# A change to a kernel

A Trainium2 kernel in raw Bass. Each change is traced through the code before it is run; then its result is given, and at the end why.

## The inputs

From the reference program:

~~~python
D_MODEL = 1024
BATCH = 1
SEQ = 4096
DEPTH = 1
DEC_BATCH = 1
DEC_SEQ = 64
PAST_LEN = 4096
CHUNK = 64
RET_HEADS = 4
RET_DK = D_MODEL // 8
RET_DV = D_MODEL // 8
RET_WIDTH = RET_HEADS * RET_DV
ATT_HEAD_DIM = 64
ATT_Q_HEADS = (D_MODEL // 2) // ATT_HEAD_DIM
ATT_KV_HEADS = 2
ATT_GROUP = ATT_Q_HEADS // ATT_KV_HEADS
ATT_WIDTH = ATT_Q_HEADS * ATT_HEAD_DIM
WINDOW = 128
MIX_WIDTH = RET_WIDTH + ATT_WIDTH
IN_WIDTH = (2 * RET_HEADS * RET_DK + RET_HEADS * RET_DV + RET_WIDTH
            + ATT_WIDTH + 2 * ATT_KV_HEADS * ATT_HEAD_DIM + ATT_WIDTH)
ROPE_BASE = 10000.0
NORM_EPS = 1e-6
GN_EPS = 1e-5
kernel_name = "hymba_retention_swa_sink_stream_step"
_drawn_inputs = setup_inputs
def setup_inputs(seed: int = 0) -> dict:
    key = jax.random.key(seed)
    ks = jax.random.split(key, 16)
    f = jnp.float32
    D = D_MODEL
    x_prompt = jax.random.normal(ks[0], (BATCH, SEQ, D), f)
    x_sample = jax.random.normal(ks[1], (DEC_BATCH, DEC_SEQ, D), f)
    c_prompt = jax.random.normal(ks[2], (BATCH, D), f)
    c_sample = jax.random.normal(ks[3], (DEC_BATCH, D), f)
    state_ret = 0.5 * jax.random.normal(ks[4], (DEPTH, DEC_BATCH, RET_HEADS, RET_DK, RET_DV), f)
    cache_k = jax.random.normal(ks[5], (DEPTH, DEC_BATCH, WINDOW, ATT_KV_HEADS, ATT_HEAD_DIM), f)
    cache_v = jax.random.normal(ks[6], (DEPTH, DEC_BATCH, WINDOW, ATT_KV_HEADS, ATT_HEAD_DIM), f)
    norm_g = 1.0 + 0.02 * jax.random.normal(ks[7], (DEPTH, D), f)
    w_ada = 0.5 * jax.random.normal(ks[8], (DEPTH, D, 3 * D), f) * D ** -0.5
    b_ada = 0.01 * jax.random.normal(ks[9], (DEPTH, 3 * D), f)
    w_in = jax.random.normal(ks[10], (DEPTH, D, IN_WIDTH), f) * D ** -0.5
    sink = 0.5 * jax.random.normal(ks[11], (DEPTH, ATT_Q_HEADS), f)
    w_out = jax.random.normal(ks[12], (DEPTH, MIX_WIDTH, D), f) * MIX_WIDTH ** -0.5
    final_g = 1.0 + 0.02 * jax.random.normal(ks[13], (D,), f)
    return {"x_prompt": x_prompt, "x_sample": x_sample, "c_prompt": c_prompt, "c_sample": c_sample,
            "state_ret": state_ret, "cache_k": cache_k, "cache_v": cache_v,
            "norm_g": norm_g, "w_ada": w_ada, "b_ada": b_ada, "w_in": w_in, "sink": sink,
            "w_out": w_out, "final_g": final_g}
def setup_inputs(seed=0):
    import zlib
    import numpy as np
    out = dict(_drawn_inputs(seed))
    spreads = {}
    factors = {'sink': 38.765, 'final_g': 7.524}
    for name, (base, spread) in spreads.items():
        noise = np.random.default_rng([zlib.crc32(name.encode()), seed]).standard_normal(out[name].shape)
        drawn = base * np.exp(spread * noise) if base else spread * noise
        out[name] = __import__('jax').numpy.asarray(drawn.astype(out[name].dtype))
    for name, factor in factors.items():
        out[name] = (out[name] * factor).astype(out[name].dtype)
    return out
~~~

## The kernel

This version passes the check below. Parts that the changes do not touch are left out, as marked.

~~~python
import itertools
from contextlib import ExitStack
import concourse.bass as bass
from concourse import mybir
F32 = mybir.dt.float32
F32R = mybir.dt.float32r
ALU = mybir.AluOpType
ACT = mybir.ActivationFunctionType
P = 128
D = 1024
KC = D // P
SEQ = 4096
NT = SEQ // P
SAMPLE = NT
HALF = P // 2
COLS = 512
# ... lines 17 to 28 left out
def build_program(nc, x_prompt, x_sample, c_prompt, c_sample, state_ret, cache_k, cache_v, norm_g, w_ada,
                  b_ada, w_in, sink, w_out, final_g, rope_tab, ident_tab, decay_tab, qdec_tab, vdec_tab,
                  y_prompt, y_sample, ret_prompt, k_prompt, v_prompt, ret_sample, k_sample,
                  v_sample, xn_dram, q_dram, k_dram, aqk_dram, p_dram, g_dram,
                  h_dram, yr_dram, gate_dram):
    ctx = ExitStack()
    with ctx:
        def sb(name, shape, dt=F32, where=ctx):
            return where.enter_context(nc.sbuf_tensor(name, shape, dt))
        def sem(name):
            return ctx.enter_context(nc.semaphore(name))
# ... lines 40 to 44 left out
        xt0 = sb("xt0", [P, D])
# ... lines 46 to 49 left out
        meansq = small[:, 10:11]
        rstd = small[:, 11:12]
        gn_var = small[:, 12:16]
        gn_rstd = small[:, 16:20]
        norm_eps = small[:, 20:21]
        gn_eps = small[:, 21:25]
        zero = small[:, 25:26]
        ssq_last = small[:, 26:27]
        phase_a = ExitStack()
        stage23 = sb("stage23", [P, 2, 2048], F32, phase_a)
        stage01 = sb("stage01", [P, 2, 2048], F32, phase_a)
        hh1 = sb("hh1", [P, KC, P], F32R, phase_a)
        hl1 = sb("hl1", [P, KC, P], F32R, phase_a)
        xn = sb("xn", [P, D], F32, phase_a)
# ... lines 64 to 80 stand in the diff
        vdec = tiny_a[:, 0:4]
        gn_stats = tiny_a[:, 4:28].rearrange("p (h s) -> p h s", h=RH)
        gn_mv = tiny_a[:, 28:36].rearrange("p (h s) -> p h s", h=RH)
        c_in = tiny_a[:, 36:52].rearrange("p (c k) -> p c k", c=2)
        c_th = tiny_a[:, 52:68].rearrange("p (c k) -> p c k", c=2)
        c_silu = tiny_a[:, 68:84].rearrange("p (k c) -> p k c", c=2)
        g_col = tiny_a[:, 84:92]
        h_scale = tiny_a[:, 108:124].rearrange("p (k c) -> p k c", c=2)
        h_shift = tiny_a[:, 124:140].rearrange("p (k c) -> p k c", c=2)
        mod_rows = s_t
        c_wide = k_t[:, 0:KC * 32].rearrange("p (k c) -> p k c", k=KC)
        bias_rows = sb("bias_rows", [P, COLS], F32, phase_a)
        phase_a.close()
        wkvh = sb("wkvh", [P, KC, KV], F32R)
# ... lines 95 to 102 left out
        v_rows = [sb(f"v_row{u}", [P, P]) for u in range(2)]
# ... lines 104 to 112 left out
        fin_g = sb("fin_g", [P, D])
        xt1 = sb("xt1", [P, D])
        old_k = sb("old_k", [P, 2, P])
        old_keys = old_k[:, 0]
        old_keys_t = old_k[:, 1]
        tiny_b = sb("tiny_b", [P, 80])
        neg_sink = tiny_b[:, 0:8]
        s_max = tiny_b[:, 8:16]
        s_bias = tiny_b[:, 16:24]
        sink_arg = tiny_b[:, 24:32]
        sums = tiny_b[:, 32:56].rearrange("p (n s) -> p n s", s=3)
        den = tiny_b[:, 56:64]
        rden = tiny_b[:, 64:72]
        sinks = tiny_b[:, 72:80]
# ... lines 127 to 133 stand in the diff
        x_banks = (xb0, xb1), (qs_b, ky_b)
        hf_first = [hf, xp[:, :].rearrange("p (k r) -> p k r", k=KC)]
# ... lines 136 to 142 stand in the diff
        mod_cols, x_evacuated, h1_front = (sem(n) for n in ("mod_cols", "x_evacuated", "h1_front"))
        w_hi_done, w_lo_done, gate_rows, gate_stored, b_rows_loaded = (
            sem(n) for n in ("w_hi_done", "w_lo_done", "gate_rows", "gate_stored", "b_rows_loaded"))
        x_loaded, rope_loaded, h_stored, yr_stored = (sem(n) for n in ("x_loaded", "rope_loaded", "h_stored", "yr_stored"))
        ssq_done, rstd_mean, rstd_done, xn_done, x_transposed, h_done, hi_done, lo_done = (
            sem(n) for n in ("ssq_done", "rstd_mean", "rstd_done", "xn_done", "x_transposed", "h_done", "hi_done", "lo_done"))
        za_ready = sem("za_ready")
        zq_read, q_done, qt_done, zk_read, k_done, k_transposed, kt_done = (
            sem(n) for n in ("zq_read", "q_done", "qt_done", "zk_read", "k_done", "k_transposed", "kt_done"))
        q_mul, k_mul = sem("q_mul"), sem("k_mul")
        vdec_done, v_done, rg_tanh, rg_done, s_ready, st_done, out_ready, upd_ready, state_done = (
            sem(n) for n in ("vdec_done", "v_done", "rg_tanh", "rg_done", "s_ready", "st_done", "out_ready",
                             "upd_ready", "state_done"))
        gn_stat_done, gn_mv_done, gn_var_done, gn_rstd_done, gn_done, yr_done = (
            sem(n) for n in ("gn_stat_done", "gn_mv_done", "gn_var_done", "gn_rstd_done", "gn_done", "yr_done"))
        state_out, wide_set = sem("state_out"), sem("wide_set")
        rows_cleared, h_front, hi_front, lo_front = sem("rows_cleared"), sem("h_front"), sem("hi_front"), sem("lo_front")
        fixed_loaded, out_tab_loaded, last_yr_loaded, hb_loaded, yr_loaded, cache_loaded, newer_loaded, older_v_loaded, kv_out = (
            sem(n) for n in ("fixed_loaded", "out_tab_loaded", "last_yr_loaded", "hb_loaded", "yr_loaded", "cache_loaded", "newer_loaded",
                             "older_v_loaded", "kv_out"))
        xb_loaded = [sem(f"xb{u}_loaded") for u in range(2)]
        y_stored = [sem(f"y{u}_stored") for u in range(2)]
        b_set, b_split, bh_hi, zb_ready = (sem(n) for n in ("b_set", "b_split", "bh_hi", "zb_ready"))
        kv_done, aq_done, qk_turned, keys_set, v_shifted, old_turned = (
            sem(n) for n in ("kv_done", "aq_done", "qk_turned", "keys_set", "v_shifted", "old_turned"))
        aqk_stored, aqk_loaded, g_stored, g_loaded = (
            sem(n) for n in ("aqk_stored", "aqk_loaded", "g_stored", "g_loaded"))
        p_stored = [sem(f"p{half}_stored") for half in range(2)]
        p_loaded = [sem(f"p{half}_loaded") for half in range(2)]
        sb_ready, max_done, bias_done, sarg_done, exp_done, pt_done, pv_ready = (
            sem(n) for n in ("sb_ready", "max_done", "bias_done", "sarg_done", "exp_done", "pt_done", "pv_ready"))
        ag_tanh, ag_done, den_done, rden_done, gate_scaled, gate_turned, ya_done, ya_hi, ya_lo = (
            sem(n) for n in ("ag_tanh", "ag_done", "den_done", "rden_done", "gate_scaled", "gate_turned", "ya_done",
                             "ya_hi", "ya_lo"))
        outer_weighed, banks_swapped = sem("outer_weighed"), sem("banks_swapped")
# ... lines 178 to 183 stand in the diff
        fsq_last_done = sem("fsq_last_done")
        fsq0_done, fsq_done, fsum_done, fmean_done, frstd_done, fin_done = (
            sem(n) for n in ("fsq0_done", "fsq_done", "fsum_done", "fmean_done", "frstd_done", "fin_done"))
        block = ctx.enter_context(nc.Block())
        def wait(eng, s, value):
            if not (isinstance(value, int) and value <= 0):
                eng.wait_ge(s, value)
        def phase_a_over(eng):
            eng.wait_ge(yr_done, SAMPLE + 1)
            eng.wait_ge(yr_stored, 16 * (SAMPLE + 1))
            eng.wait_ge(state_out, 32)
        def heads(ap, n=RH):
            return ap.rearrange("p (h d) -> p h d", h=n)
        w_in_k = w_in.rearrange("(k p) n -> p k n", p=P)
        w_out_k = w_out.rearrange("(k p) n -> p k n", p=P)
        w_out_a = [w_out[COLS + g * KV:COLS + (g + 1) * KV, :].rearrange("(j d) n -> d j n", d=HD) for g in range(2)]
        w_ada_k = w_ada.rearrange("(p k) n -> p k n", k=KC)
        w_ada_h = w_ada_k[:, :, 0:2 * D].rearrange("p k (m h c) -> p k m h c", m=2, h=2)
        ada_halves = [[("ada", [w_ada_h[:, k, :, h, :] for k in (2 * s, 2 * s + 1)]) for s in range(4)] for h in range(2)]
        w_halves = [[("w", w_in_k[:, 4 * h:4 * h + 4, off:off + COLS], g, 4 * h)
                     for g, off in enumerate((OFF_RQ, OFF_RK, OFF_RV, OFF_RG))] for h in range(2)]
        pieces = ada_halves[0] + w_halves[0][0:2] + ada_halves[1] + w_halves[0][2:4] + w_halves[1]
        FIRST_ADA, FIRST_W = ((0, 1, 2, 3), (6, 7, 8, 9)), ((4, 5, 10, 11), (12, 13, 14, 15))
        FIRST_GATE = len(pieces)
        pieces += [("gate", w_ada_k[:, 2 * s:2 * s + 2, 2 * D:3 * D]) for s in range(4)]
        N_EARLY = len(pieces)
        pieces += [("kv", w_in_k[:, :, OFF_KV:OFF_KV + KV])]
        pieces += [("w", w_in_k[:, 4 * s:4 * s + 4, off:off + COLS], g, 4 * s)
                   for g, off in ((0, OFF_AQ), (1, OFF_AG)) for s in range(2)]
# ... lines 213 to 221 stand in the diff
        split_pieces = [n for n, p in enumerate(pieces) if p[0] in ("w", "kv")]
        split_no = {n: i for i, n in enumerate(split_pieces)}
        ada_no = {n: i for i, n in enumerate(n for n, p in enumerate(pieces) if p[0] in ("ada", "gate"))}
        def stage_view(n):
            ap = stages[slot_of[n]]
            if pieces[n][0] == "ada":
                return ap.rearrange("p (k m c) -> p k m c", k=2, m=2)
            width = {"w": COLS, "gate": D, "kv": KV}[pieces[n][0]]
            return ap.rearrange("p (k n) -> p k n", n=width)
        def wait_piece_used(eng, n):
            if n in split_no:
                eng.wait_ge(w_lo_done, split_no[n] + 1)
            else:
                eng.wait_ge(ada_used, ada_no[n] + 1)
        def load_piece(eng, n):
            before = [m for m in range(n) if slot_of[m] == slot_of[n]]
            if before:
                wait_piece_used(eng, before[-1])
            if pieces[n][0] == "ada":
                for kk, src in enumerate(pieces[n][1]):
                    eng.dma_start(stage_view(n)[:, kk], src).then_inc(stage_loaded[slot_of[n]], 16)
            elif isinstance(pieces[n][1], list):
                for g, src in enumerate(pieces[n][1]):
                    eng.dma_start(stage_view(n)[g * HD:(g + 1) * HD], src).then_inc(stage_loaded[slot_of[n]], 16)
            else:
                eng.dma_start(stage_view(n), pieces[n][1]).then_inc(stage_loaded[slot_of[n]], 16)
        def arrived(eng, n):
            eng.wait_ge(stage_loaded[slot_of[n]], 16 * turn_of[n])
# ... lines 250 to 254 left out
        def free_of_phase_a(eng, n):
            if n > N_EARLY:
                eng.wait_ge(za_ready, 4 * SAMPLE + pieces[n][2] + 1)
# ... lines 258 to 265 left out
        B_KV, B_Q, B_GATE, B_OUT, B_OUT_LATE = N_EARLY, N_EARLY + 1, N_EARLY + 3, N_EARLY + 5, N_EARLY + 7
# ... lines 267 to 305 left out
        def static(i):
            return isinstance(i, int)
        def z_bank(i, t, g):
            if static(i) and t <= 1:
                return ((za0, za1, xb0, qs_b), (ky_b, xb1, za0, za1))[t][g]
            return (za0, za1)[g % 2]
# ... lines 312 to 318 left out
        def _(sp):
            for c, src in enumerate((c_prompt, c_sample)):
                sp.dma_start(c_in[:, c, :], src.rearrange("b (p k) -> (b p) k", k=KC)).then_inc(c_loaded, 16)
            sp.dma_start(ident[:, :], ident_tab).then_inc(c_loaded, 16)
            sp.dma_start(xt0[:, :], x_prompt[0:P, :]).then_inc(x_loaded, 16)
            for n in range(4):
                load_piece(sp, n)
            sp.wait_ge(rows_cleared, 1)
            for j in range(4):
                first = (j // 2) * D + (j % 2) * KV
                for h in range(2):
                    sp.dma_start(bias_rows[32 * j:32 * j + 2, h * KV:(h + 1) * KV],
                                 b_ada[:, first + h * COLS:first + h * COLS + KV].partition_broadcast(2)).then_inc(mod_loaded, 16)
            for j in range(2):
                for h in range(2):
# ... lines 334 to 340 stand in the diff
            sp.dma_start(decay[:, :], decay_tab).then_inc(tab_loaded, 16)
            sp.dma_start(qdec[:, :], qdec_tab.partition_broadcast(P)).then_inc(tab_loaded, 16)
# ... lines 343 to 348 stand in the diff
                                 src.rearrange("(i r) (k j c) -> r k i j c", r=32, j=4, c=32)[:, :, :, j, :]
                                 ).then_inc(loaded, 16)
            def slot(i, u):
                t = 2 * i + u
                if static(i) and t == SAMPLE:
                    for n in range(B_GATE, B_OUT):
                        load_piece(sp, n)
# ... lines 356 to 376 stand in the diff
                    wait(sp, q_done, t + 1)
                    sp.dma_start(q_dram[t], q_row[:, :]).then_inc(q_stored, 16)
                    wait(sp, q_stored, 16 * t)
                    load_blocks(q_row, q_dram[t], q_loaded)
                if static(i) and t + 2 == SAMPLE:
                    sp.wait_ge(b_set, 1)
                    sp.dma_start(xt0[HALF:P, :], x_sample).then_inc(x_loaded, 16)
                if not static(i) or t + 1 <= SAMPLE:
# ... lines 385 to 390 stand in the diff
                    sp.wait_ge(b_split, 1)
                    sp.dma_start(hf[:, :, :].rearrange("p k r -> p (k r)"), h_dram[1]).then_inc(hb_loaded, 16)
                if not static(i) or t >= 1:
                    wait(sp, yr_done, t)
                    sp.dma_start(yr_dram[t - 1], r_out[:, :]).then_inc(yr_stored, 16)
                if not pe_turns(i, t) and (not static(i) or t < SAMPLE):
                    wait(sp, k_done, t + 1)
                    sp.dma_start(k_dram[t], k_row[:, :]).then_inc(k_stored, 16)
                    wait(sp, k_stored, 16 * t)
                    wait(sp, x_turned, t)
                    load_blocks(k_in, k_dram[t], k_loaded)
                if static(i) and t < 4:
                    load_piece(sp, FIRST_GATE + t)
# ... lines 404 to 425 left out
            sp.dma_start(ret_sample.rearrange("h k v -> k h v"), heads(state_s[:, :])).then_inc(state_out, 16)
# ... lines 427 to 460 left out
            load_blocks(yr_in, yr_dram[0], yr_loaded)
            def slot_b(i, u):
# ... lines 463 to 507 left out
                if not static(i) or 2 <= t <= SAMPLE:
                    wait(sp, yr_turned, t - 1)
                    load_blocks(yr_in, yr_dram[t - 1], yr_loaded)
                if static(i) and t == SAMPLE:
                    sp.wait_ge(b_split, SAMPLE + 1)
                    load_blocks(hf_flat, yr_dram[t], last_yr_loaded)
                if mid:
# ... lines 515 to 520 left out
                    else:
                        sp.dma_start(xts[1 - u][:, :], x_prompt[bass.ts(t - 1, P), :]).then_inc(xb_loaded[1 - u], 16)
# ... lines 523 to 535 left out
        def _(pool):
# ... lines 537 to 543 left out
            def prep(i, u):
# ... lines 545 to 548 left out
                wait(pool, xn_done, t)
                nc.gpsimd.tensor_tensor(rstd, meansq, neg_half[:, 0:1], ALU.pow).then_inc(rstd_done, 1)
            def slot(i, u):
# ... lines 552 to 560 left out
                if static(i) and t == NT - 2:
                    pool.wait_ge(xn_done, NT)
                    nc.gpsimd.memset(xt0[0:HALF, :], 0.0).then_inc(b_set, 1)
# ... lines 564 to 569 left out
            def slot_b(i, u):
# ... lines 571 to 581 left out
                        pool.wait_ge(fsum_done, t - 1)
                    wait(pool, fin_done, t - 3)
                    nc.gpsimd.tensor_tensor(rstd, meansq, neg_half[:, 0:1], ALU.pow).then_inc(frstd_done, 1)
                if static(i) and t == SAMPLE + 1:
                    pool.wait_ge(y_stored[0], 16 * (NT // 2))
                    nc.gpsimd.memset(xt0[0:HALF, :], 0.0).then_inc(b_set, 1)
                if not static(i) or 1 <= t < SAMPLE:
                    wait(pool, pv_ready, t)
                    nc.gpsimd.tensor_tensor(v_prev[:, :], (old_keys_t if static(i) and t == 1 else v_rows[1 - u])[:, :], zero.to_broadcast([P, P]),
                                            ALU.add).then_inc(v_shifted, 1)
            phase_tiles(pool, slot_b, SAMPLE + 3, lead=2)
        @block.scalar
        def _(act):
            act.wait_ge(c_loaded, 48)
# ... lines 596 to 602 stand in the diff
                x = xp if static(i) and t == 1 else xt0
                nc.scalar.activation(xn[:, :], x[:, :], ACT.Square, scale=D ** -0.5, accum_out=ssq[:, 0:1]).then_inc(ssq_done, 1)
            def evacuate(t):
                act.wait_ge(x_transposed, t + 1)
                for half in range(2):
                    last = nc.scalar.activation(hf_first[t][:, 4 * half:4 * half + 4, :].rearrange("p k r -> p (k r)"),
                                                x_banks[t][half][:, :], ACT.Copy)
                last.then_inc(x_evacuated, 1)
            def modulate_second(half):
                act.wait_ge(mod_ready, half + 1)
                act.wait_ge(x_evacuated, 2)
                for k in range(4 * half, 4 * half + 4):
                    last = nc.scalar.activation(hf_first[1][:, k, :], hf_first[1][:, k, :], ACT.Identity,
                                                bias=h_shift[:, k, 0:1], scale=h_scale[:, k, 0:1])
# ... lines 617 to 620 left out
            def modulate(i, u, sample=False):
                t = 2 * i + u
                wait(act, x_turned, t - 1)
                wait(act, h_stored, 16 * t)
                wait(act, lo_done, t)
                c, lo = (1, HALF) if sample else (0, 0)
                if sample:
                    nc.scalar.activation(hf[:, :, 0:HALF], heads(xn[:, :], KC)[:, :, 0:HALF], ACT.Copy)
                for k in range(KC):
                    src = xn[:, k * P + lo:(k + 1) * P]
                    last = nc.scalar.activation(hf[:, k, lo:P], src, ACT.Identity, bias=h_shift[:, k, c:c + 1],
                                                scale=h_scale[:, k, c:c + 1])
                last.then_inc(h_done, 1)
            def split_hb(i, u):
                t = 2 * i + u
                wait(act, hb_loaded, 16 * (t + 1))
                if static(i) and t == 0:
                    act.wait_ge(za_ready, 4 * (SAMPLE + 1))
                if static(i) and t == 1:
                    act.wait_ge(out_ready, SAMPLE + 1)
# ... lines 641 to 659 stand in the diff
                    nc.scalar.activation(v_row[:, :], z_bank(i, t, 2)[:, :], ACT.Copy).then_inc(v_done, 1)
                if static(i) and t == SAMPLE + 1:
                    split_hb(0, 0)
                    for n in range(B_OUT, B_OUT_LATE):
                        split_hi(act, n)
                if front:
                    if pe_turns(i, t):
# ... lines 667 to 675 stand in the diff
            square(0, 1)
            split_hi(act, FIRST_W[0][1])
            evacuate(1)
            modulate_second(0)
            for n in FIRST_W[0][2:4] + FIRST_W[1][0:2]:
                split_hi(act, n)
# ... lines 682 to 687 stand in the diff
            def softmax(i, u, half):
                t = 2 * i + u
                n = 2 * t + half + 1
                wait(act, bias_done, n)
                wait(act, pt_done, n - 2)
                p_out = p_in[:, half].rearrange("p b (g k c) -> p b g k c", g=2, k=3)
                for g in range(2):
                    scores_g = s_banks[2 * half + g]
                    for c in range(2):
                        m = 4 * half + 2 * g + c
                        whole, part = 2 * c * P, P + c * HALF
                        nc.scalar.activation(p_out[:, :, g, 2 * c, :],
                                             scores_g[:, whole:whole + P].rearrange("p (b c) -> p b c", b=4), ACT.Exp,
                                             bias=s_bias[:, m:m + 1], scale=SCORE_SCALE, accum_out=sums[:, m, 0:1])
                        nc.scalar.activation(p_out[:, 2 * c:2 * c + 2, g, 1, :],
                                             scores_g[:, part:part + HALF].rearrange("p (b c) -> p b c", b=2), ACT.Exp,
                                             bias=s_bias[:, m:m + 1], scale=SCORE_SCALE, accum_out=sums[:, m, 1:2])
# ... lines 705 to 723 left out
            def gate_tanh(i, u):
# ... lines 725 to 727 left out
                for g in range(2):
                    cols = slice(g * KV, (g + 1) * KV)
                    last = nc.scalar.activation(blocked(a_gates[u][:, cols]), by_blocks(ag_bank(i, t)[:, cols]), ACT.Tanh, scale=0.5)
# ... lines 731 to 765 left out
            def slot_b(i, u):
# ... lines 767 to 776 left out
                def squares_of_row():
# ... lines 778 to 780 left out
                    nc.scalar.activation(squares[:, 0:COLS], xr[:, 0:COLS], ACT.Square, scale=D ** -0.5, accum_out=ssq[:, 0:1]).then_inc(fsq0_done, 1)
                    wait(act, x1_added, t - 2)
                    wait(act, fsq0_done, t - 2)
                    if static(i) and t - 3 == SAMPLE:
                        for n, (sums_of, done) in enumerate(((ssq[:, 1:2], fsq_done), (ssq_last, fsq_last_done))):
                            row = slice(COLS + n * KV, COLS + (n + 1) * KV)
                            act.wait_ge(x1_added, t - 2 + n)
                            nc.scalar.activation(squares[:, row], xr[:, row], ACT.Square, scale=D ** -0.5, accum_out=sums_of).then_inc(done, 1)
                    else:
                        nc.scalar.activation(squares[:, COLS:D], xr[:, COLS:D], ACT.Square, scale=D ** -0.5, accum_out=ssq[:, 1:2]).then_inc(fsq_done, 1)
# ... lines 791 to 820 left out
        def _(dve):
# ... lines 822 to 830 left out
            def normalise(i, u):
                t = 2 * i + u
                wait(dve, rstd_done, t + 1)
                x = xp if static(i) and t == 1 else xt0
                V.tensor_scalar(xn[:, :], x[:, :], rstd, None, ALU.mult).then_inc(xn_done, 1)
            def turn_x(i, u):
                t = 2 * i + u
                wait(dve, xp_loaded, 4 * 16 * (t - 1))
                V.transpose(xn[:, :], xp[:, :]).then_inc(x_turned, 1)
            def split_h(i, u):
                t = 2 * i + u
                wait(dve, h_done, t + 1)
                wait(dve, za_ready, 4 * (t - 1))
                V.tensor_copy(hhs[u][:, :, :], hf[:, :, :]).then_inc(hi_done, 1)
                wait(dve, hi_done, t + 1)
                V.tensor_tensor(hls[u][:, :, :], hf[:, :, :], hhs[u][:, :, :].bitcast(F32), ALU.subtract).then_inc(lo_done, 1)
# ... lines 847 to 861 left out
            def rotate_queries(i, t):
                wait(dve, za_ready, 4 * t + 1)
# ... lines 864 to 868 left out
                rotate(t, z_bank(i, t, 0), q_row, zq_read, q_mul, q_done, swap_of(i, t))
            def rotate_keys(i, t):
                wait(dve, za_ready, 4 * t + 2)
                wait(dve, upd_ready, t)
                wait(dve, q_done, t + 1)
                rotate(t, z_bank(i, t, 1), k_row, zk_read, k_mul, k_done, swap_of(i, t))
            def decay_values(i, t):
                wait(dve, za_ready, 4 * t + 3)
                V.tensor_tensor(heads(v_dec[:, :]), heads(z_bank(i, t, 2)[:, :]), vdec.unsqueeze(2).to_broadcast([P, RH, DK]),
                                ALU.mult).then_inc(vdec_done, 1)
            def gate_values(i, t):
                wait(dve, rg_tanh, t + 1)
                V.scalar_tensor_tensor(r_gate[:, :], r_gate[:, :], 1.0, z_bank(i, t, 3)[:, :], ALU.add, ALU.mult).then_inc(rg_done, 1)
            def slot(i, u):
                t = 2 * i + u
                front = not static(i) or t <= SAMPLE
                back = not static(i) or t >= 1
                nxt = (i + (u + 1) // 2, (u + 1) % 2)
                more = not static(i) or t + 1 <= SAMPLE
                if static(i) and t == 0:
                    return
                if not static(i) or 2 <= t <= SAMPLE:
# ... lines 891 to 897 stand in the diff
                    wait(dve, out_ready, t - 1)
# ... lines 899 to 904 stand in the diff
                if static(i) and t == SAMPLE + 1:
                    split_hb(0, 0)
                if back:
                    wait(dve, out_ready, t)
                    wait(dve, gn_mv_done, t - 1)
                    for h in range(RH):
                        last = V.bn_stats(gn_stats[:, h, :], out_b[:, h * DK:(h + 1) * DK])
                    last.then_inc(gn_stat_done, 1)
                    wait(dve, gn_stat_done, t)
                    wait(dve, gn_var_done, t - 1)
                    wait(dve, upd_ready, t)
                    st = state_s if static(i) and t - 1 == SAMPLE else state
                    for h in range(RH):
                        cols = slice(h * DK, (h + 1) * DK)
                        last = V.scalar_tensor_tensor(st[:, cols], st[:, cols], GAMMA[h] ** P, upd_b[:, cols], ALU.mult, ALU.add)
                    last.then_inc(state_done, 1)
# ... lines 921 to 927 stand in the diff
                    wait(dve, yr_stored, 16 * (t - 1))
                    for h in range(RH):
                        cols = slice(h * DK, (h + 1) * DK)
                        last = V.tensor_scalar(r_out[:, cols], out_b[:, cols], gn_mv[:, h, 0:1], gn_rstd[:, h:h + 1],
                                               ALU.subtract, ALU.mult)
                    last.then_inc(gn_done, 1)
                    wait(dve, gn_done, t)
                    wait(dve, rg_done, t)
                    V.scalar_tensor_tensor(r_out[:, :], r_out[:, :], 0.5, r_gate[:, :], ALU.mult, ALU.mult).then_inc(yr_done, 1)
                if front:
                    rotate_keys(i, t)
                    wait(dve, out_ready, t)
                    if pe_turns(i, t):
                        wait(dve, q_turned, t + 1)
                        V.tensor_tensor(q_t[:, :], turned_banks(t)[0][:, :], qdec[:, :], ALU.mult).then_inc(qt_done, 1)
                    else:
                        wait(dve, q_loaded, 4 * 16 * t)
                        V.transpose(q_t[:, :], q_row[:, :]).then_inc(q_turned, 1)
                        wait(dve, q_turned, t + 1)
                        V.tensor_tensor(q_t[:, :], q_t[:, :], qdec[:, :], ALU.mult).then_inc(qt_done, 1)
                if static(i) and t == NT - 2:
                    split_lo(dve, B_KV)
                if more:
                    split_h(*nxt)
                if front:
                    decay_values(i, t)
# ... lines 954 to 956 left out
                    gate_values(i, t)
# ... lines 958 to 991 left out
            def split_half(t, h):
                ks = slice(4 * h, 4 * h + 4)
                hi_sem, lo_sem = ((hi_front, lo_front), (hi_done, lo_done))[h]
# ... lines 995 to 998 left out
            normalise(0, 0)
# ... lines 1000 to 1002 left out
            split_lo(dve, FIRST_W[0][0])
            normalise(0, 1)
            split_lo(dve, FIRST_W[0][1])
            dve.wait_ge(h1_front, 1)
            split_half(1, 0)
            modulation(1)
            for n in FIRST_W[0][2:4]:
                split_lo(dve, n)
            modulate_first(1)
            split_half(0, 1)
            for n in FIRST_W[1][0:3]:
                split_lo(dve, n)
            rotate_queries(0, 0)
            split_lo(dve, FIRST_W[1][3])
# ... lines 1017 to 1027 stand in the diff
                                GAMMA[h] ** -HALF, None, ALU.mult)
            phase_tiles(dve, slot, SAMPLE + 1, lead=3)
            dve.wait_ge(out_ready, SAMPLE + 1)
            def row_max(i, u, half):
                t = 2 * i + u
                n = 2 * t + half + 1
                wait(dve, sb_ready, n)
                wait(dve, sarg_done, n - 1)
                for g in range(2):
                    if static(i) and t == 0:
                        for outside in (slice(0, P), slice(3 * HALF, 4 * HALF)):
                            V.tensor_scalar(s_banks[2 * half + g][:, outside], s_banks[2 * half + g][:, outside], 0.0, MASKED,
                                            ALU.mult, ALU.add).then_inc(first_masked, 1)
                        dve.wait_ge(first_masked, 4 * half + 2 * g + 2)
# ... lines 1042 to 1186 left out
            def slot_b(i, u):
# ... lines 1188 to 1192 left out
                nxt = (i + (u + 1) // 2, (u + 1) % 2)
# ... lines 1194 to 1223 left out
                if not static(i) or 2 <= t + 1 <= SAMPLE:
                    split_hb(*nxt)
# ... lines 1226 to 1247 left out
        def _(pe):
# ... lines 1249 to 1260 left out
            def transpose_x(t):
                pe.wait_ge(xn_done, t + 1)
                for k in range(KC):
                    last = nc.tensor.transpose(x_banks[t][k // 4][:, (k % 4) * P:(k % 4 + 1) * P],
                                               xn[:, k * P:(k + 1) * P], ident[:, :])
# ... lines 1266 to 1283 left out
            def dense_half(t, g, h, part):
                hi_sem, lo_sem = ((hi_front, lo_front), (hi_done, lo_done))[h]
                n = split_no[FIRST_W[h][g]] + 1
                first, last = h == 0 and part[0] == 0, h == 1 and part[-1] == 1
                for p in part:
# ... lines 1289 to 1295 left out
                    ins = dense(z_bank(0, t, g)[:, :], hhs[t], hls[t], group(g), part=(p,), chunks=range(4 * h, 4 * h + 4),
# ... lines 1297 to 1305 left out
            def first_tiles_a():
# ... lines 1307 to 1326 left out
                for g in range(4):
                    dense_half(0, g, 1, every).then_inc(za_ready, 1)
                dense_half(1, 0, 1, every).then_inc(za_ready, 1)
                turn_rows(0, q_row, q_done, turned_banks(0)[0], q_turned)
                dense_half(1, 1, 1, every).then_inc(za_ready, 1)
                turn_rows(0, k_row, k_done, turned_banks(0)[1], k_transposed)
# ... lines 1333 to 1335 left out
                dense(z_bank(0, 1, 2)[:, :], hhs[1], hls[1], group(2)).then_inc(za_ready, 1)
                pe.wait_ge(zk_read, 1)
                dense(z_bank(0, 1, 3)[:, :], hhs[1], hls[1], group(3)).then_inc(za_ready, 1)
# ... lines 1339 to 1349 left out
            def retain(i, t):
# ... lines 1351 to 1353 left out
                for h in range(RH):
                    c = slice(h * DK, (h + 1) * DK)
                    last = mm(qs_b[:, c], k_t[:, c], q_t[:, c], start=True, stop=True)
# ... lines 1357 to 1359 left out
                for h in range(RH):
                    c = slice(h * DK, (h + 1) * DK)
                    last = mm(upd_b[:, c], k_row[:, c], v_dec[:, c], start=True, stop=True)
                last.then_inc(upd_ready, 1)
                wait(pe, gn_done, t - 1)
                st = state_s if static(i) and t - 1 == SAMPLE else state
                for h in range(RH):
                    c = slice(h * DK, (h + 1) * DK)
                    mm(out_b[:, c], q_t[:, c], st[:, c], start=True, stop=False)
                    wait(pe, st_done, t)
                    last = mm(out_b[:, c], s_t[:, c], v_row[:, c], start=False, stop=True)
                last.then_inc(out_ready, 1)
            def slot(i, u):
# ... lines 1373 to 1379 left out
                if front:
                    wait(pe, lo_done, t + 1)
                    wait(pe, v_done, t)
                    dense(za0[:, :], h_hi, h_lo, group(0)).then_inc(za_ready, 1)
# ... lines 1384 to 1391 left out
                if front:
                    wait(pe, rg_done, t)
                    dense(za1[:, :], h_hi, h_lo, group(1)).then_inc(za_ready, 1)
                    if pe_turns(i, t):
                        wait(pe, st_done, t)
                        turn_rows(t, q_row, q_done, turned_banks(t)[0], q_turned)
                    wait(pe, zq_read, t + 1)
                    dense(za0[:, :], h_hi, h_lo, group(2)).then_inc(za_ready, 1)
                    wait(pe, zk_read, t + 1)
                    dense(za1[:, :], h_hi, h_lo, group(3), part=(0, 1), last=False)
                    if pe_turns(i, t):
                        turn_rows(t, k_row, k_done, turned_banks(t)[1], k_transposed)
                    dense(za1[:, :], h_hi, h_lo, group(3), part=(2,), first=False).then_inc(za_ready, 1)
# ... lines 1405 to 1591 left out
_SHAPES = {"x_prompt": (SEQ, D), "x_sample": (HALF, D), "c_prompt": (1, D), "c_sample": (1, D),
# ... lines 1593 to 1619 left out
~~~

## The check

Each version is built for the chip and then run in the instruction-level simulator with its race detector on. The run must end, and the outputs must be finite and agree with the reference within bounds. A version can fail by a data race, a semaphore race, a deadlock, NaN or inf, wrong values, a read of memory that it has not written, or a refusal by the build. The simulator fills memory that was never written with NaN and refuses most reads of bytes that still belong to an earlier tile.

## Change 1, to the kernel above

~~~diff
--- before.py
+++ after.py
@@ -64,17 +64,12 @@
         rope = sb("rope", [P, 192], F32, phase_a)
         xp = sb("xp", [P, D], F32, phase_a)
         k_in = xp[:, 0:COLS]
-        q_row = sb("q_row", [P, COLS], F32, phase_a)
-        k_row = sb("k_row", [P, COLS], F32, phase_a)
-        q_t = sb("q_t", [P, COLS], F32, phase_a)
         k_t = sb("k_t", [P, COLS], F32, phase_a)
-        v_row = sb("v_row", [P, COLS], F32, phase_a)
-        v_dec = sb("v_dec", [P, COLS], F32, phase_a)
         s_t = sb("s_t", [P, COLS], F32, phase_a)
         state = sb("state", [P, COLS], F32, phase_a)
-        state_s = sb("state_s", [P, COLS], F32, phase_a)
-        r_gate = sb("r_gate", [P, COLS], F32, phase_a)
-        r_out = sb("r_out", [P, COLS], F32, phase_a)
+        stage45 = sb("stage45", [P, 2, 2048], F32, phase_a)
+        q_row, k_row, q_t, v_row = (stage45[:, 0, n * COLS:(n + 1) * COLS] for n in range(4))
+        v_dec, r_gate, r_out, state_s = (stage45[:, 1, n * COLS:(n + 1) * COLS] for n in range(4))
         decay = sb("decay", [P, COLS], F32, phase_a)
         qdec = sb("qdec", [P, COLS], F32, phase_a)
         tiny_a = sb("tiny_a", [P, 176], F32, phase_a)
@@ -127,7 +122,7 @@
         xts = [xt0, xt1]
         hf_flat = hf[:, 0:4, :].rearrange("p k r -> p (k r)")
         hhs, hls = [hh0, hh1], [hl0, hl1]
-        stages = [stage01[:, 0], stage01[:, 1], stage23[:, 0], stage23[:, 1]]
+        stages = [stage01[:, 0], stage01[:, 1], stage23[:, 0], stage23[:, 1], stage45[:, 0], stage45[:, 1]]
         bank = [ctx.enter_context(nc.psum_tensor(f"bank{i}", [P, COLS], F32)) for i in range(8)]
         za0, za1, xb0, xb1, qs_b, ky_b, out_b, upd_b = bank
         swap = xb1
@@ -136,7 +131,7 @@
         qv_b, kg_b, out0_b, out1_b = bank[0:4]
         s_banks = bank[4:8]
         c_loaded, mod_loaded, tab_loaded, state_loaded = (sem(n) for n in ("c_loaded", "mod_loaded", "tab_loaded", "state_loaded"))
-        stage_loaded = [sem(f"stage{n}_loaded") for n in range(4)]
+        stage_loaded = [sem(f"stage{n}_loaded") for n in range(6)]
         c_tanh, c_ready, const_set, ada_used, mod_rows_out, mod_transposed, mod_ready = (
             sem(n) for n in ("c_tanh", "c_ready", "const_set", "ada_used", "mod_rows_out",
                              "mod_transposed", "mod_ready"))
@@ -178,6 +173,7 @@
         yr_turned, first_masked = sem("yr_turned"), sem("first_masked")
         q_stored, q_loaded, q_turned = sem("q_stored"), sem("q_loaded"), sem("q_turned")
         k_stored, k_loaded = sem("k_stored"), sem("k_loaded")
+        x1_loaded = sem("x1_loaded")
         xn_stored, xp_loaded, x_turned = sem("xn_stored"), sem("xp_loaded"), sem("x_turned")
         yr_hi, yr_split, o0_ready, o1_ready, o0_read, o1_read, x0_added, x1_added = (
             sem(n) for n in ("yr_hi", "yr_split", "o0_ready", "o1_ready", "o0_read", "o1_read", "x0_added", "x1_added"))
@@ -213,9 +209,10 @@
         for g, off in ((2, 0), (3, COLS)):
             pieces += [("w", w_out_k[:, 0:4, off:off + COLS], g, 0)]
             pieces += [("w", [w[:, :, off:off + COLS] for w in w_out_a], g, 4)]
-        slot_of, turn_of, turns = [], [], [0] * 4
+        slot_of, turn_of, turns = [], [], [0] * 6
+        early_slots = (0, 1, 2, 3, 4, 5, 0, 1, 2, 3, 4, 5, 0, 1, 2, 3, 0, 1, 2, 3)
         for n in range(len(pieces)):
-            s = n % 4 if n < N_EARLY else n % 2
+            s = early_slots[n] if n < N_EARLY else n % 2
             slot_of.append(s)
             turns[s] += len(pieces[n][1]) if isinstance(pieces[n][1], list) else 1
             turn_of.append(turns[s])
@@ -334,7 +331,7 @@
                     sp.dma_start(bias_rows[64 + 32 * j + 2:64 + 32 * j + 3, h * KV:(h + 1) * KV],
                                  norm_g[:, h * COLS + j * KV:h * COLS + (j + 1) * KV]).then_inc(mod_loaded, 16)
             load_piece(sp, 4)
-            sp.dma_start(xp[:, :], x_prompt[P:2 * P, :]).then_inc(x_loaded, 16)
+            sp.dma_start(xp[:, :], x_prompt[P:2 * P, :]).then_inc(x1_loaded, 16)
             for n in range(5, 12):
                 load_piece(sp, n)
             sp.dma_start(rope[:, :], rope_tab[0]).then_inc(rope_loaded, 16)
@@ -343,6 +340,8 @@
             sp.dma_start(vdec, vdec_tab).then_inc(tab_loaded, 16)
             for n in range(12, FIRST_GATE):
                 load_piece(sp, n)
+            sp.wait_ge(xn_done, 1)
+            sp.dma_start(xt0[:, :], x_prompt[2 * P:3 * P, :]).then_inc(x_loaded, 16)
             def load_blocks(dst, src, loaded):
                 for j in range(4):
                     sp.dma_start(dst[32 * j:32 * (j + 1), :].rearrange("r (k i c) -> r k i c", i=4, c=32),
@@ -356,21 +355,19 @@
                     sp.wait_ge(h_stored, 16 * (SAMPLE + 1))
                     sp.wait_ge(lo_done, SAMPLE + 1)
                     sp.dma_start(hf[:, :, :].rearrange("p k r -> p (k r)"), h_dram[0]).then_inc(hb_loaded, 16)
-                if not static(i) or 1 <= t < SAMPLE:
+                if not static(i) or 2 <= t < SAMPLE:
                     wait(sp, xn_done, t + 2)
                     sp.dma_start(xn_dram[t + 1], xn[:, :]).then_inc(xn_stored, 16)
                 if static(i) and t == 0:
+                    wait_piece_used(sp, FIRST_W[0][3])
                     sp.dma_start(heads(state_s[:, :]), state_ret.rearrange("h k v -> k h v")).then_inc(state_loaded, 16)
                     sp.wait_ge(h_front, 2)
                     sp.dma_start(h_dram[0], hf[:, :, :].rearrange("p k r -> p (k r)")).then_inc(h_stored, 16)
-                if not static(i) or t + 2 < SAMPLE:
+                if not static(i) or 1 <= t < SAMPLE - 2:
                     wait(sp, xn_done, t + 2)
                     sp.dma_start(xt0[:, :], x_prompt[bass.ts(t + 2, P), :]).then_inc(x_loaded, 16)
-                if not static(i) or 1 <= t < SAMPLE:
+                if not static(i) or 2 <= t < SAMPLE:
                     wait(sp, xn_stored, 16 * t)
-                    if static(i) and t == 1:
-                        sp.wait_ge(h_stored, 16 * 2)
-                        sp.wait_ge(lo_done, 2)
                     wait(sp, kt_done, t)
                     load_blocks(xp, xn_dram[t + 1], xp_loaded)
                 if not pe_turns(i, t) and (not static(i) or t < SAMPLE):
@@ -385,6 +382,13 @@
                     wait(sp, h_done, t + 2)
                     src = xp[:, :] if static(i) and t == 0 else hf[:, :, :].rearrange("p k r -> p (k r)")
                     sp.dma_start(h_dram[t + 1], src).then_inc(h_stored, 16)
+                    if static(i) and t == 0:
+                        sp.wait_ge(xn_done, 3)
+                        sp.dma_start(xn_dram[2], xn[:, :]).then_inc(xn_stored, 16)
+                        sp.wait_ge(xn_stored, 16)
+                        sp.wait_ge(h_stored, 16 * 2)
+                        sp.wait_ge(lo_done, 2)
+                        load_blocks(xp, xn_dram[2], xp_loaded)
                     wait(sp, zk_read, t + 1)
                     sp.dma_start(rope[:, :], rope_tab[t + 1]).then_inc(rope_loaded, 16)
                 if static(i) and t == SAMPLE + 1:
@@ -596,7 +600,10 @@
             nc.scalar.activation(c_th, c_in, ACT.Tanh, scale=0.5).then_inc(c_tanh, 1)
             def square(i, u):
                 t = 2 * i + u
-                wait(act, x_loaded, 16 * (t + 1))
+                if static(i) and t == 1:
+                    act.wait_ge(x1_loaded, 16)
+                else:
+                    wait(act, x_loaded, 16 if static(i) and t == 0 else 16 * t)
                 if static(i) and 1 <= t <= 2:
                     act.wait_ge(x_transposed, t)
                 wait(act, rstd_mean, t)
@@ -641,19 +648,26 @@
                 else:
                     wait(act, zb_ready, 3 if static(i) and t == 2 else 3 * t)
                 nc.scalar.activation(h_of(i, t)[0][:, :, :], hf[:, :, :], ACT.Copy).then_inc(bh_hi, 1)
+            def gate_tanh_a(i, t):
+                wait(act, za_ready, 4 * t + 4)
+                wait(act, yr_done, t)
+                nc.scalar.activation(r_gate[:, :], z_bank(i, t, 3)[:, :], ACT.Tanh, scale=0.5).then_inc(rg_tanh, 1)
             def slot(i, u):
                 t = 2 * i + u
                 front = not static(i) or t <= SAMPLE
                 back = not static(i) or t >= 1
                 nxt = (i + (u + 1) // 2, (u + 1) % 2)
                 if not static(i) or 1 <= t < SAMPLE:
-                    square(*nxt)
+                    if not (static(i) and t == 1):
+                        square(*nxt)
                     modulate(*nxt, sample=static(i) and t + 1 == SAMPLE)
                 if static(i) and t == NT - 2:
                     split_hi(act, B_KV)
                 if static(i) and t == SAMPLE:
                     for n in range(B_Q, B_OUT):
                         split_hi(act, n)
+                if static(i) and t == 0:
+                    gate_tanh_a(i, t)
                 if front:
                     wait(act, vdec_done, t + 1)
                     wait(act, out_ready, t)
@@ -667,9 +681,8 @@
                         wait(act, k_transposed, 2 if t else 1)
                         wait(act, s_ready, t)
                         nc.scalar.activation(k_t[:, :], turned_banks(t)[1][:, :], ACT.Copy).then_inc(kt_done, 1)
-                    wait(act, za_ready, 4 * t + 4)
-                    wait(act, yr_done, t)
-                    nc.scalar.activation(r_gate[:, :], z_bank(i, t, 3)[:, :], ACT.Tanh, scale=0.5).then_inc(rg_tanh, 1)
+                    if not (static(i) and t == 0):
+                        gate_tanh_a(i, t)
             square(0, 0)
             evacuate(0)
             split_hi(act, FIRST_W[0][0])
@@ -682,6 +695,7 @@
             modulate_second(1)
             for n in FIRST_W[1][2:4]:
                 split_hi(act, n)
+            square(1, 0)
             phase_tiles(act, slot, SAMPLE + 1, lead=3)
             act.wait_ge(out_ready, SAMPLE + 1)
             act.wait_ge(k_done, SAMPLE + 1)
@@ -891,7 +905,7 @@
                     wait(dve, k_loaded, 4 * 16 * (t - 1))
                     wait(dve, s_ready, t - 1)
                     V.transpose(k_t[:, :], k_in).then_inc(kt_done, 1)
-                if more:
+                if more and not (static(i) and t == 1):
                     normalise(*nxt)
                 if back:
                     wait(dve, s_ready, t)
@@ -899,6 +913,8 @@
                     V.tensor_tensor(s_t[:, :], qs_b[:, :], decay[:, :], ALU.mult).then_inc(st_done, 1)
                 if front:
                     rotate_queries(i, t)
+                if static(i) and t == 1:
+                    turn_x(1, 0)
                 if static(i) and t == SAMPLE:
                     for n in range(B_Q, B_GATE):
                         split_lo(dve, n)
@@ -921,7 +937,7 @@
                     for h in range(RH):
                         last = V.bn_aggr(gn_mv[:, h, :], gn_stats[:, h, :])
                     last.then_inc(gn_mv_done, 1)
-                if more:
+                if more and not (static(i) and t == 1):
                     turn_x(*nxt)
                 if back:
                     wait(dve, gn_rstd_done, t)
@@ -1017,11 +1033,12 @@
             dve.wait_ge(h_done, 2)
             split_half(1, 1)
             rotate_keys(0, 0)
+            normalise(1, 0)
             dve.wait_ge(tab_loaded, 48)
+            decay_values(0, 0)
+            gate_values(0, 0)
             dve.wait_ge(q_turned, 1)
             V.tensor_tensor(q_t[:, :], turned_banks(0)[0][:, :], qdec[:, :], ALU.mult).then_inc(qt_done, 1)
-            decay_values(0, 0)
-            gate_values(0, 0)
             dve.wait_ge(state_loaded, 16)
             for h in range(RH):
                 V.tensor_scalar(state_s[:, h * DK:(h + 1) * DK], state_s[:, h * DK:(h + 1) * DK],
~~~

### Trace

**1. Hunks, in order.**
- Allocation: `q_row, k_row, q_t, v_row` become quarters of `stage45[:, 0]`; `v_dec, r_gate, r_out, state_s` become quarters of `stage45[:, 1]`. `k_t`, `s_t`, `state` now come first.
- `stages` grows to six views and `stage_loaded` to six semaphores.
- New semaphore `x1_loaded`.
- `early_slots` maps the 20 early pieces.
- sp: tile 1 counts on `x1_loaded`; tile 2 is loaded into `xt0` before the slots. The store and reload of `xn_dram[2]` move into slot 0, and `state_s` waits for a piece.
- ACT: new `square` counts, `gate_tanh_a`, and `square(1, 0)` before the slots.
- DVE: `normalise(1, 0)` goes to the preamble, `turn_x(1, 0)` after `rotate_queries`, and `decay_values`/`gate_values` of tile 0 before the `q_turned` wait.

**2. Space and operands.** Removed: eight rows of 512 fp32, 8 × 2048 = 16384 bytes. Added: 2 × 2048 × 4 = 16384 bytes. Growth is zero. The new names are 2-D views, so `q_row[:, :]`, `heads(state_s[:, :])` and `dst[32 * j:...]` slice as before, partition step included. They stay fp32 SBUF operands, so no engine gets a new kind of operand.

**3. Slot table.** The pieces are 0-3 ada, 4-5 w, 6-9 ada, 10-11 w, 12-15 w, 16-19 gate. `early_slots` gives 4→4, 5→5, 6-9→0-3, 10→4, 11→5, 12-15→0-3, 16-19→0-3. Piece 10 waits for piece 4 through `w_lo_done` 1, piece 11 for piece 5 through 2, and pieces 12-15 for 6-9 through `ada_used`. Piece 20 still follows 16 in slot 0, and 21 follows 17 in slot 1. `turns` counts two DMAs for a list piece, and `load_piece` increments twice for an ada piece. The counts agree.

**4. Does an activation buffer overwrite a piece still being read?** Slots 4 and 5 last hold pieces 10 and 11, whose split numbers are 2 and 3.
- `q_row` and `k_row` are written by DVE in `rotate_queries(0, 0)`, behind `split_lo` of 10 and 11 on the same queue, and behind `wait(dve, za_ready, 4 * t + 1)`. That increment ends `dense_half(0, 0, 1, every)`, which uses piece 12, split after both.
- `r_gate` is written by ACT after `wait(act, za_ready, 4 * t + 4)`, later still.
- `v_row` waits for `vdec_done` 1, which follows on DVE.
- `q_t`, `v_dec` and `r_out` are DVE writes further down.
- `state_s` is a DMA write and is not covered by those. The new `wait_piece_used(sp, FIRST_W[0][3])` is `w_lo_done >= 4`, piece 11 done. The low part subtracts the high part, so ACT's read is behind it as well, as far as the printed order tells.

**5. `x_loaded` counts.** Tile 0 gives 16, tile 2 gives 32, and sp slot t=1 loads tile 3 for 48. `square` waits 16 for tile 0, `x1_loaded` 16 for tile 1, and 16·t after: tile 2 at 32, tile 3 at 48. Middle trip: tile 16 waits 256, which is tile 0 plus tiles 2..16, 16 loads. Last: `1 <= t < SAMPLE - 2` ends at t=29 with tile 31, total 496; `x_sample` adds 16 and `square(32)` waits 512. Can two increments meet one wait? Each load waits for the `xn_done` of the preceding occupant of `xt0`, which its `square` precedes. No.

**6. `xt0` for tile 2.** The new load is behind `sp.wait_ge(xn_done, 1)`. That follows ACT's `square(0, 0)` through `rstd_done` and DVE's own read. Pieces 12-15 are issued earlier on sp and wait only for `ada_used`, so nothing in the tile loop holds this load.

**7. `square(1, 0)` hoisted.** It writes `xn` and `ssq`. `static(i) and 1 <= t <= 2` keeps `x_transposed >= 2`, so PE has finished with tile 1's `xn`; `rstd_mean >= 2` protects `ssq`. ACT reaches it after `split_hi` of 14 and 15, which DVE's `split_lo` of 15 needs first anyway. In slot 1 the second call is suppressed, so `ssq_done` is not counted twice.

**8. `normalise(1, 0)` early.** It needs `rstd_done` 3, hence pool's prep of tile 2. The prep waits for `xn_done` 2, already given. The pool lines placing that prep are left out; the printed passing order put this normalise before any gn work on DVE, so pool's prep cannot lie behind gn of tile 0. DVE work newly placed after it is `decay_values(0, 0)`, `gate_values(0, 0)`, `q_t` and `state_s`; no printed pool wait names these.

**9. The reload of `xp`.** Slot 0 of sp stores `h_dram[1]` from `xp`, waits `xn_done` 3, stores `xn_dram[2]`, waits `xn_stored` 16, `h_stored` 32, `lo_done` 2, then loads blocks into `xp`. The readers of `xp` are square and normalise of tile 1, the h store and both splits; all are covered. The dropped `kt_done` wait guarded `k_in`. Is `k_in` in use for tile 0? The DVE preamble takes `turned_banks(0)` for `q_t` and ACT's `k_transposed` branch has a value for t=0, so tile 0 is turned by PE and `k_in` is unused. The t=1 load into `k_in` waits `x_turned` 1, after `turn_x` read `xp`.

**10. `turn_x(1, 0)`.** It waits `xp_loaded` 64, which four DMAs give. It overwrites `xn`, whose DMA read ended before the reload was issued. ACT's `modulate` waits `x_turned` 1, `h_stored` 32, `lo_done` 2, all met. The later counts hold: at t=2 sp stores `xn_dram[3]` and waits `xn_stored` 32, the second store.

**11. Deadlock around slots 0 and 1.** DVE: `normalise`, decay, gate (needs `rg_tanh` 1), then `q_turned`, state, slot 1. ACT: `square(1, 0)`, gate tanh first (needs `za_ready` 4), then the `v_row` copy (needs `vdec_done` 1), `k_t`, slot 1. Tanh precedes the wait on decay, so there is no cycle; with the old ACT order the copy would also have followed decay. In slot 1 ACT blocks on `x_turned` 1 until DVE has passed `s_ready` 1 and `rotate_queries(0, 1)`. PE's scores for tile 0 need `q_t` and `k_t`, both given before that, and `za_ready` 5 needs no slot-1 ACT work. The rope reload for tile 1 now follows the new sp block, which needs only `xn_done` 3, `h_done` 2 and `lo_done` 2, all preamble work.

**12. PSUM.** `gate_values(0, 0)` reads `qs_b` and `decay_values(0, 0)` reads `xb0` earlier than before, after `za_ready` 4 and 3. Neither bank is written by PE for tile 1's dense groups (`ky_b, xb1, za0, za1`). The banks in `turned_banks(0)` are left out, but in the old order q was turned before `decay_values(0, 0)` and `gate_values(0, 0)` read theirs, so no new conflict follows from the printed lines.

**13. Overlay by phase B.** `phase_a.close()` hands these bytes to later tensors, and the permutation moves late DMA sources: `r_out` moves from offset 70400 to 68352 and `state_s` from 66304 to 70400, counted from `stage23`. `phase_a_over` waits `yr_done`, `yr_stored` and `state_out`, which covers both wherever they lie. Tensors written under narrower waits stand in omitted lines, so this remains open.

**14. Weighing.** No printed line yields a fault. The riskiest new access is the `state_s` DMA into slot 5, closed by `wait_piece_used(sp, FIRST_W[0][3])`; next is the early reload of `xp`, closed by `h_stored` 32 and `lo_done` 2. The residue is a race in the omitted phase B writes over the permuted buffers. The forecast is a pass.

Verdict before the run: it passes the check (chance of passing: 75 in 100).

### Result

The version passed the check. It also gave the right result on a Trainium2 chip.

## Why change 1 passed

A near version failed with a semaphore race:

~~~text
SemaphoreRace: SP (I-78) increments semaphore 125:x_loaded from 16 to 32 and is not ordered after Activation (I-1449)'s wait for it >= 16, which can be met by SP (I-55) (incremented it to 16) and also by this update: on hardware the wait may pass after either.
~~~

From that version to this one:

~~~diff
--- before.py
+++ after.py
@@ -65,10 +65,10 @@
         xp = sb("xp", [P, D], F32, phase_a)
         k_in = xp[:, 0:COLS]
+        k_t = sb("k_t", [P, COLS], F32, phase_a)
+        s_t = sb("s_t", [P, COLS], F32, phase_a)
+        state = sb("state", [P, COLS], F32, phase_a)
         stage45 = sb("stage45", [P, 2, 2048], F32, phase_a)
         q_row, k_row, q_t, v_row = (stage45[:, 0, n * COLS:(n + 1) * COLS] for n in range(4))
         v_dec, r_gate, r_out, state_s = (stage45[:, 1, n * COLS:(n + 1) * COLS] for n in range(4))
-        k_t = sb("k_t", [P, COLS], F32, phase_a)
-        s_t = sb("s_t", [P, COLS], F32, phase_a)
-        state = sb("state", [P, COLS], F32, phase_a)
         decay = sb("decay", [P, COLS], F32, phase_a)
         qdec = sb("qdec", [P, COLS], F32, phase_a)
@@ -174,4 +174,5 @@
         q_stored, q_loaded, q_turned = sem("q_stored"), sem("q_loaded"), sem("q_turned")
         k_stored, k_loaded = sem("k_stored"), sem("k_loaded")
+        x1_loaded = sem("x1_loaded")
         xn_stored, xp_loaded, x_turned = sem("xn_stored"), sem("xp_loaded"), sem("x_turned")
         yr_hi, yr_split, o0_ready, o1_ready, o0_read, o1_read, x0_added, x1_added = (
@@ -331,6 +332,5 @@
                                  norm_g[:, h * COLS + j * KV:h * COLS + (j + 1) * KV]).then_inc(mod_loaded, 16)
             load_piece(sp, 4)
-            sp.dma_start(xp[:, :], x_prompt[P:2 * P, :]).then_inc(x_loaded, 16)
-            sp.wait_ge(xn_done, 1)
+            sp.dma_start(xp[:, :], x_prompt[P:2 * P, :]).then_inc(x1_loaded, 16)
             for n in range(5, 12):
                 load_piece(sp, n)
@@ -341,4 +341,5 @@
             for n in range(12, FIRST_GATE):
                 load_piece(sp, n)
+            sp.wait_ge(xn_done, 1)
             sp.dma_start(xt0[:, :], x_prompt[2 * P:3 * P, :]).then_inc(x_loaded, 16)
             def load_blocks(dst, src, loaded):
@@ -600,5 +601,8 @@
             def square(i, u):
                 t = 2 * i + u
-                wait(act, x_loaded, 16 * (t + 1))
+                if static(i) and t == 1:
+                    act.wait_ge(x1_loaded, 16)
+                else:
+                    wait(act, x_loaded, 16 if static(i) and t == 0 else 16 * t)
                 if static(i) and 1 <= t <= 2:
                     act.wait_ge(x_transposed, t)
~~~

The easiest thing to break was `x_loaded`. In the starting kernel `load_piece(sp, 4)` shared slot 0 with piece 0, so `wait_piece_used` held SP on `ada_used` before the `xp` load. That wait likely ordered the `xp` load's increment behind ACT's first `x_loaded` wait or behind the increment that this wait counted; the PE lines between are left out. With six slots, piece 4 is first in slot 4, `before` is empty, and SP waits for nothing there.

The near version still put the `xp` load on `x_loaded`. The message shows the effect: an SP update from 16 to 32 that can also meet ACT's wait for 16. I-78 is likely the `xp` load, I-55 the first `xt0` load, and I-1449 `square(0, 0)`. Its `sp.wait_ge(xn_done, 1)` came after the `xp` load, too late.

The passing version gives that load `x1_loaded`, awaited at 16 for tile 1 alone. The second `x_loaded` update is now tile 2, behind `sp.wait_ge(xn_done, 1)`, hence behind ACT's wait.

The deciding rule is the message's: a further increment that can also meet a wait must be ordered after that wait or after the increments that the wait counted. The Trainium skill's DMA page supports it on hardware: two DMAs in flight on one semaphore can fill the count before the first has landed.

The trace in hindsight. The forecast was right. Step 5 decided it: separate `x1_loaded`, and each later `x_loaded` increment behind an `xn_done`; its counts 256, 496 and 512 recount correctly. Step 4 is false in one detail: `k_row` is written by `rotate_keys(0, 0)`, behind `za_ready` 2, not by `rotate_queries(0, 0)`; that call comes later on the same DVE queue, so the step's conclusion stands. Step 9's list of the readers of `xp` leaves out `modulate_second`, which reads it through `hf_first[1]`. Step 3 saw the new slots but did not note that piece 4 loses its wait, and step 14 ranked the `state_s` and `xp` DMAs as riskier. Step 8 (pool's prep), step 12 (`turned_banks`) and step 13 (phase B overlay) rested on left-out lines; the run shows no failure from them. Step 13's offsets recount correctly.

To carry over. When staging slots are added, list which loads lose the slot-reuse wait in front of them, and check that any DMA issued after it on a shared semaphore is still ordered behind the earlier count's wait or behind the increments which that wait counted.
